# A change to a kernel

A Trainium2 kernel in Tile. Each change is traced through the code before it is run; then its result is given, and at the end why.

## The inputs

From the reference program:

~~~python
D_MODEL = 2048
BATCH = 1
SEQ = 256
DEPTH = 2
HEAD_DIM = 128
N_GROUPS = 4
HEADS_PER_GROUP = D_MODEL // (N_GROUPS * HEAD_DIM)
GROUP_WIDTH = HEADS_PER_GROUP * HEAD_DIM
DIFF_QK_DIM = HEAD_DIM // 2
Q_BLOCK = 128
MOBA_BLOCK = 256
MOBA_TOPK = 3
MOBA_Q_CHUNK = 32
ROPE_THETA = 10000.0
NORM_EPS = 1e-6
DIFF_SUBLN_EPS = 1e-5
FFN_HIDDEN = -(-8 * D_MODEL // (3 * 256)) * 256
SPLIT_SIZES = (GROUP_WIDTH, GROUP_WIDTH, GROUP_WIDTH, HEADS_PER_GROUP,
               GROUP_WIDTH, GROUP_WIDTH, GROUP_WIDTH,
               GROUP_WIDTH, GROUP_WIDTH, GROUP_WIDTH,
               GROUP_WIDTH, GROUP_WIDTH, GROUP_WIDTH)
IN_COLS = sum(SPLIT_SIZES)
kernel_name = 'hybrid_parallel_heads_fox_moba_diff_stickbreak'
_drawn_inputs = setup_inputs
def setup_inputs(seed: int = 0) -> dict:
    key = jax.random.key(seed)
    ks = jax.random.split(key, 16)
    f32 = jnp.float32
    def nrm(k, shape, scale):
        return jax.random.normal(k, shape, f32) * scale
    return {
        'x': nrm(ks[0], (BATCH, SEQ, D_MODEL), 1.0),
        'w_in': nrm(ks[1], (DEPTH, D_MODEL, IN_COLS), D_MODEL ** -0.5),
        'b_fgate': nrm(ks[2], (DEPTH, HEADS_PER_GROUP), 0.1),
        'w_out': nrm(ks[3], (DEPTH, D_MODEL, D_MODEL), D_MODEL ** -0.5),
        'diff_lq1': nrm(ks[4], (DEPTH, DIFF_QK_DIM), 0.1),
        'diff_lk1': nrm(ks[5], (DEPTH, DIFF_QK_DIM), 0.1),
        'diff_lq2': nrm(ks[6], (DEPTH, DIFF_QK_DIM), 0.1),
        'diff_lk2': nrm(ks[7], (DEPTH, DIFF_QK_DIM), 0.1),
        'diff_subln': 1.0 + nrm(ks[8], (DEPTH, HEAD_DIM), 0.02),
        'attn_norm': 1.0 + nrm(ks[9], (DEPTH, D_MODEL), 0.02),
        'w_gate': nrm(ks[10], (DEPTH, D_MODEL, FFN_HIDDEN), D_MODEL ** -0.5),
        'w_up': nrm(ks[11], (DEPTH, D_MODEL, FFN_HIDDEN), D_MODEL ** -0.5),
        'w_down': nrm(ks[12], (DEPTH, FFN_HIDDEN, D_MODEL), FFN_HIDDEN ** -0.5),
        'ffn_norm': 1.0 + nrm(ks[13], (DEPTH, D_MODEL), 0.02),
        'final_norm': 1.0 + nrm(ks[14], (D_MODEL,), 0.02),
    }
def setup_inputs(seed=0):
    import zlib
    import numpy as np
    out = dict(_drawn_inputs(seed))
    spreads = {}
    factors = {'b_fgate': 4.133, 'diff_subln': 5.739, 'ffn_norm': 3.142, 'final_norm': 2.795}
    for name, (base, spread) in spreads.items():
        noise = np.random.default_rng([zlib.crc32(name.encode()), seed]).standard_normal(out[name].shape)
        drawn = base * np.exp(spread * noise) if base else spread * noise
        out[name] = jnp.asarray(drawn.astype(out[name].dtype))
    for name, factor in factors.items():
        out[name] = (out[name] * factor).astype(out[name].dtype)
    return out
~~~

## The kernel

This version passes the check below.

~~~python
import math
from collections import deque
from contextlib import ExitStack
import numpy as np
import concourse.bass as bass
import concourse.tile as tile
from concourse import mybir
from concourse._compat import with_exitstack
F32 = mybir.dt.float32
F32R = mybir.dt.float32r
BF16 = mybir.dt.bfloat16
AF = mybir.ActivationFunctionType
ALU = mybir.AluOpType
AX = mybir.AxisListType.X
PSUM = bass.MemoryType.PSUM
P = 128
D = 2048
S = 256
DEPTH = 2
WARM = 9
NH = 4
HD = 128
GW = NH * HD
NJ = D // P
FFN = 5632
NF = FFN // P
GC = 512
NFC = FFN // GC
EPS = 1e-6
SUB_EPS = 1e-5
NEG = -3.0e38
ORDER = ("diff", "moba", "fox", "sb")
COL0 = {"fox": 0, "moba": 3 * GW + NH, "diff": 6 * GW + NH, "sb": 9 * GW + NH}
FG0 = 3 * GW
HEAD0 = {"fox": 0, "moba": 4, "diff": 8, "sb": 12}
def turned(n):
    return np.arange(n).reshape(n // GC, 4, 4, 32).transpose(0, 2, 1, 3).reshape(-1)
def pair_columns(name, which, hp):
    c0 = COL0[name] + (0 if which == "q" else GW) + hp * 2 * HD
    base = c0 + np.arange(2 * HD).reshape(2, HD)
    if name == "moba":
        h = base.reshape(2, 2, 64)
        return h.transpose(1, 0, 2).reshape(-1)
    if name == "diff":
        h = base.reshape(2, 2, 2, 32)
        return h.transpose(2, 0, 1, 3).reshape(-1)
    return base.reshape(-1)
C_COS = {"moba": 0, "diff": 512}
C_ID = 1024
C_ONE = C_ID + P
C_U = C_ONE + P
C_SL = C_U + P
C_KEEP = C_SL + P
C_TRI = C_KEEP
C_NU = C_TRI + P
C_NONE = C_NU + P
C_MQ = C_NONE + P
C_MK = C_MQ + P
C_ALL = C_MK + P
def constants():
    c = np.zeros((P, C_ALL), np.float32)
    pos = np.arange(S, dtype=np.float32)
    for name, dim in (("moba", HD), ("diff", HD // 2)):
        inv = (1.0 / (np.float32(10000.0) ** (np.arange(0, dim, 2, dtype=np.float32) / np.float32(dim)))).astype(np.float32)
        ang = (pos[:, None] * inv[None, :]).astype(np.float32)
        r = P // (dim // 2)
        c[:, C_COS[name]:C_COS[name] + S] = np.tile(np.cos(ang).T, (r, 1))
        c[:, C_COS[name] + S:C_COS[name] + 2 * S] = np.tile(np.sin(ang).T, (r, 1))
    i = np.arange(P)[:, None]
    j = np.arange(P)[None, :]
    for at, m in ((C_ID, i == j), (C_ONE, i == i + 0 * j), (C_U, i > j), (C_TRI, i <= j), (C_SL, i < j)):
        c[:, at:at + P] = m
    c[:, C_NU:C_NU + P] = -1.0 * (i >= j)
    c[:, C_NONE:C_NONE + P] = -1.0
    c[:, C_MQ:C_MQ + P] = np.where(j > i, NEG, 0.0)
    c[:, C_MK:C_MK + P] = np.where(j <= i, NEG, 0.0)
    return c
V_GA, V_GF, V_WF, V_SUB, V_B, V_LAM = 0, 16, 32, 96, 97, 104
V_LAYER = V_LAM + 4 * 64
V_FIN = DEPTH * V_LAYER
V_ALL = V_FIN + 16
def lay_out(inp):
    pd, pf = turned(D), turned(FFN)
    x_t = np.ascontiguousarray(inp["x"][0].T[pd].reshape(NJ, P, S).transpose(1, 0, 2))
    vec = np.zeros((P, V_ALL), np.float32)
    blocks = np.empty((sum(n for _, _, n in plan()), P, 1024), np.float32)
    at = 0
    def put(w, rows, cols, wide):
        nonlocal at
        m = w[rows][:, cols] if not isinstance(cols, slice) else w[rows, cols]
        k = 1024 // wide
        nb = m.shape[0] // (k * P)
        blocks[at:at + nb] = m.reshape(nb, k, P, wide).transpose(0, 2, 1, 3).reshape(nb, P, 1024)
        at += nb
    for l in range(DEPTH):
        w_in, every = inp["w_in"][l][pd], slice(None)
        v = vec[:, l * V_LAYER:(l + 1) * V_LAYER]
        v[:, V_GA:V_GA + 16] = inp["attn_norm"][l][pd].reshape(16, P).T
        v[:, V_GF:V_GF + 16] = inp["ffn_norm"][l][pd].reshape(16, P).T
        v[:, V_WF:V_WF + 64] = w_in[:, FG0:FG0 + NH].reshape(16, P, NH).transpose(1, 0, 2).reshape(P, 64)
        v[:, V_SUB] = inp["diff_subln"][l]
        v[:, V_B:V_B + NH] = inp["b_fgate"][l]
        for n, name in enumerate(("diff_lq1", "diff_lk1", "diff_lq2", "diff_lk2")):
            v[:, V_LAM + 64 * n:V_LAM + 64 * (n + 1)] = inp[name][l]
        for kind, what, nb in plan():
            if what[0] != l:
                continue
            if kind == "pair":
                put(w_in, every, pair_columns(*what[1:]), 256)
            elif kind == "v":
                c0 = COL0[what[1]] + 2 * GW
                put(w_in, every, slice(c0, c0 + GW), 512)
            elif kind == "out":
                order = np.concatenate([HEAD0[g] * P + np.arange(GW) for g in ORDER])
                put(inp["w_out"][l], order[what[2] * 256:what[2] * 256 + 256], np.arange(what[1] * GC, what[1] * GC + GC), GC)
            elif kind == "ffn":
                c = slice(what[1] * GC, what[1] * GC + GC)
                for n, name in enumerate(("w_gate", "w_up")):
                    blocks[at:at + NJ, :, n * GC:n * GC + GC] = inp[name][l][:, c][pd].reshape(NJ, P, GC)
                at += NJ
            elif kind == "down":
                put(inp["w_down"][l], pf, slice(what[1] * GC, what[1] * GC + GC), GC)
            else:
                put(inp["w_down"][l], pf, pd[what[1] * 256:what[1] * 256 + 256], 256)
    vec[:, V_FIN:V_FIN + 16] = inp["final_norm"][pd].reshape(16, P).T
    return {"x_t": x_t, "vec": vec, "w": blocks, "consts": constants()}
OUT_ORDER = [(0, kb) for kb in range(6)] + [(1, 0), (1, 1), (0, 6), (0, 7)] + [(1, kb) for kb in range(2, 8)]
OUT_ORDER += [(c, kb) for c in range(2, 4) for kb in range(8)]
def plan():
    out = []
    for l in range(DEPTH):
        for g in ORDER:
            pairs = [("pair", (l, g, which, hp), 4) for which in ("q", "k") for hp in range(2)]
            v = [("v", (l, g), 8)]
            out += v + pairs if g == ORDER[0] else pairs + v
        out += [("out", (l, c, kb), 1) for c, kb in OUT_ORDER]
        out += [("ffn", (l, c), NJ) for c in range(NFC)]
        out += [("down", (l, c), NFC * 2) for c in range(3)]
        out += [("last", (l, c), NFC) for c in (6, 7)]
    return out
@with_exitstack
def trunk(ctx: ExitStack, tc: tile.TileContext, x_t, vec, w, consts, y_t):
    nc = tc.nc
    V, A, G, T = nc.vector, nc.scalar, nc.gpsimd, nc.tensor
    cp = ctx.enter_context(tc.tile_pool(name="cp", bufs=1))
    big = ctx.enter_context(tc.tile_pool(name="big", bufs=1))
    wp = ctx.enter_context(tc.tile_pool(name="wp", bufs=3))
    tp = ctx.enter_context(tc.tile_pool(name="tp", bufs=2))
    ps = ctx.enter_context(tc.tile_pool(name="ps", bufs=4, space=PSUM))
    dr = ctx.enter_context(tc.tile_pool(name="dr", bufs=2, space=bass.MemoryType.DRAM))
    ctx.enter_context(tc.manual_schedule())
    n_blocks = sum(n for _, _, n in plan())
    raws, halves = {}, {}
    RAW, SPLIT = 4, 3
    def load(b):
        raws[b] = wp.tile([P, 1024], F32, name=f"raw{b}", tag="raw", bufs=RAW)
        nc.sync.dma_start(raws[b], w[b])
    def split_parts(b, parts=1):
        raw = raws.pop(b)
        hi = wp.tile([P, 1024], F32R, name=f"hi{b}", tag="hi", bufs=SPLIT)
        lo = wp.tile([P, 1024], F32R, name=f"lo{b}", tag="lo", bufs=SPLIT)
        n = 1024 // parts
        for i in range(parts):
            c = slice(i * n, i * n + n)
            A.activation(hi[:, c], raw[:, c], AF.Copy)
            V.tensor_tensor(lo[:, c], raw[:, c], hi[:, c].bitcast(F32), op=ALU.subtract)
            yield
        halves[b] = (hi, lo)
    def split(b):
        for _ in split_parts(b):
            pass
    vecs = cp.tile([P, V_ALL], F32, name="vecs")
    x_all = big.tile([P, NJ, S], F32, name="x_all")
    xs = [x_all[:, j] for j in range(NJ)]
    con = cp.tile([P, C_KEEP], F32, name="con")
    con_in = big.tile([P, C_ALL - C_KEEP], F32, name="con_in", tag="t13")
    nc.scalar.dma_start(vecs[:, :V_GF], vec[:, :V_GF])
    beside = {b: [(x_all[:, 2 * b:2 * b + 2], x_t[:, 2 * b:2 * b + 2])] for b in range(1, NJ // 2)}
    for b, (to, of, c0, c1) in enumerate([(con, consts, C_ID, C_KEEP), (con, consts, 512, C_ID), (con, consts, 0, 512),
                                          (vecs, vec, V_GF, V_ALL)]):
        beside[NJ // 2 + b] = [(to[:, c0:c1], of[:, c0:c1])]
    beside[NJ // 2 + 4] = [(con_in, consts[:, C_KEEP:])]
    raws[0] = wp.tile([P, 1024], F32, name="raw0", tag="raw", bufs=RAW)
    for j in range(2):
        nc.sync.dma_start(xs[j], x_t[:, j])
        nc.sync.dma_start(raws[0][:, j * 512:j * 512 + 512], w[0][:, j * 512:j * 512 + 512])
    loaded, done_split = 1, 0
    def run_ahead(b):
        nonlocal loaded, done_split
        while done_split < min(b + SPLIT, n_blocks):
            while loaded < min(done_split + RAW, n_blocks):
                for to, of in beside.get(loaded, ()):
                    nc.sync.dma_start(to, of)
                load(loaded)
                loaded += 1
            if done_split < NJ // 2:
                parts = split_parts(done_split, 1 if done_split else 2)
                for j in range(2 * done_split, 2 * done_split + 2):
                    halves_of_x(j, vcol(0, V_GA + j))
                    next(parts, None)
                for _ in parts:
                    pass
            else:
                split(done_split)
            done_split += 1
    def cst(at, n=P):
        return con[:, at:at + n]
    ident = cst(C_ID)
    id_bf = cp.tile([P, P], BF16, name="id_bf")
    mq_bf = cp.tile([P, P], BF16, name="mq_bf")
    mk_bf = cp.tile([P, P], BF16, name="mk_bf")
    con_r = cp.tile([P, 4, P], F32R, name="con_r")
    tri_r, nu_r, none_r, one_r = (con_r[:, n] for n in range(4))
    def vcol(l, at, n=1):
        return vecs[:, l * V_LAYER + at:l * V_LAYER + at + n]
    evacs, background, spare = deque(), deque(), deque()
    def step(queue):
        if queue:
            try:
                next(queue[0])
            except StopIteration:
                queue.popleft()
                return step(queue)
    def tick():
        step(evacs)
        step(background)
        step(spare)
    def finish(steps):
        while True:
            try:
                next(steps)
            except StopIteration as e:
                return e.value
    def drain(queue):
        while queue:
            step(queue)
    xh = {}
    state = {}
    def new_norm():
        state["acc"] = tp.tile([P, S], F32, name="acc", tag="acc", bufs=1)
    def square_sum(j):
        if j == 0:
            A.activation(state["acc"], xs[0], AF.Square)
        else:
            sq = tp.tile([P, S], F32, name="sq", tag="sq")
            A.activation(sq, xs[j], AF.Square)
            G.tensor_tensor(state["acc"], state["acc"], sq, op=ALU.add)
    def halves_of_x(j, gain, E=V):
        xh[j] = big.tile([P, 2 * S], F32R, name=f"xh{j}", tag=f"xh{j}")
        A.activation(xh[j][:, :S], xs[j], AF.Copy, scale=gain)
        E.scalar_tensor_tensor(xh[j][:, S:], xs[j], gain, xh[j][:, :S].bitcast(F32), op0=ALU.mult, op1=ALU.subtract)
    def inv_sqrt(out, v, n):
        t = tp.tile([P, 2, 8], F32, name="isq", tag="isq")
        A.activation(t[:, 0, :n], v, AF.Ln)
        A.activation(t[:, 0, :n], t[:, 0, :n], AF.Exp, scale=-0.5)
        V.tensor_tensor(t[:, 1, :n], t[:, 0, :n], t[:, 0, :n], op=ALU.mult)
        V.tensor_tensor(t[:, 1, :n], t[:, 1, :n], v, op=ALU.mult)
        V.tensor_scalar(t[:, 1, :n], t[:, 1, :n], -0.5, 1.5, op0=ALU.mult, op1=ALU.add)
        V.tensor_tensor(out, t[:, 0, :n], t[:, 1, :n], op=ALU.mult)
    def diag_product(cols):
        diag = tp.tile([P, 2, P], F32, name="diag", tag="diag", bufs=1)
        for t in range(2):
            V.tensor_scalar(diag[:, t], ident, cols[:, t:t + 1], None, op0=ALU.mult)
        yield
        pbc = ps.tile([P, 512], F32, name="pbc", tag="at")
        for t in range(2):
            T.matmul(pbc[:, t * P:(t + 1) * P], cst(C_ONE), diag[:, t], start=t == 0, stop=t == 1)
        return pbc
    def norm_steps():
        acc = state["acc"]
        yield
        pst = ps.tile([P, 512], F32, name="pss", tag="at")
        for t in range(2):
            T.matmul(pst[:, t:t + 1], acc[:, t * P:(t + 1) * P], cst(C_ONE, 1), start=t == 0, stop=t == 1)
        yield
        v = tp.tile([P, 2], F32, name="v", tag="nv")
        V.tensor_scalar(v, pst[:, :2], 1.0 / D, EPS, op0=ALU.mult, op1=ALU.add)
        rcol = tp.tile([P, 2], F32, name="rcol", tag="rcol")
        inv_sqrt(rcol, v, 2)
        state["rcol"] = rcol
    def attn_norm_steps(l):
        yield from norm_steps()
        pbc = yield from diag_product(state["rcol"])
        rbc = tp.tile([P, S], F32, name="rbc", tag="rbc", bufs=1)
        A.activation(rbc, pbc[:, :S], AF.Copy)
        state["rbc"] = rbc
        rope = tp.tile([P, 4, S], F32, name="rope", tag="back", bufs=1)
        for n in range(4):
            V.tensor_tensor(rope[:, n], con[:, n * S:(n + 1) * S], rbc, op=ALU.mult)
        state["rope"] = {"moba": (rope[:, 0], rope[:, 1]), "diff": (rope[:, 2], rope[:, 3])}
    block = 0
    def pair_product(src):
        nonlocal block
        out = ps.tile([P, 2, S], F32, name="pp", tag="mm")
        for kb in range(4):
            run_ahead(block)
            hi, lo = halves.pop(block)
            for kk in range(4):
                k = kb * 4 + kk
                xk = src[k]
                for c in range(2):
                    at = kk * 256 + c * P
                    T.matmul(out[:, c], hi[:, at:at + P], xk[:, S:], start=k == 0 and c == 0, stop=False)
                    T.matmul(out[:, c], lo[:, at:at + P], xk[:, :S], start=False, stop=False)
                    T.matmul(out[:, c], hi[:, at:at + P], xk[:, :S], start=False, stop=k == NJ - 1 and c == 1)
            block += 1
            tick()
        return out
    def v_product():
        nonlocal block
        outs = [ps.tile([P, GW], F32, name=f"pv{t}", tag="mm") for t in range(2)]
        for kb in range(8):
            rows_block(x_source, outs, kb, 8)
        return outs
    def x_source(k):
        while k not in xh:
            step(evacs)
        return xh[k]
    def rows_block(source, outs, kb, n_b):
        nonlocal block
        run_ahead(block)
        hi, lo = halves.pop(block)
        for kk in range(2):
            wh, wl = hi[:, kk * GC:(kk + 1) * GC], lo[:, kk * GC:(kk + 1) * GC]
            xk = source(2 * kb + kk)
            first, last = kb == 0 and kk == 0, kb == n_b - 1 and kk == 1
            for t in range(2):
                xhi, xlo = xk[:, t * P:(t + 1) * P], xk[:, S + t * P:S + (t + 1) * P]
                T.matmul(outs[t], xlo, wh, start=first, stop=False)
                T.matmul(outs[t], xhi, wl, start=False, stop=False)
                T.matmul(outs[t], xhi, wh, start=False, stop=last)
        block += 1
        tick()
    def gate_up_product(tag):
        nonlocal block
        outs = [[ps.tile([P, GC], F32, name=f"{n}{t}", tag=tag) for t in range(2)] for n in ("gate", "up")]
        for k in range(NJ):
            run_ahead(block)
            hi, lo = halves.pop(block)
            xk = x_source(k)
            for t in range(2):
                xhi, xlo = xk[:, t * P:(t + 1) * P], xk[:, S + t * P:S + (t + 1) * P]
                for st, wt, first, last in ((xlo, hi, k == 0, False), (xhi, lo, False, False), (xhi, hi, False, k == NJ - 1)):
                    for n in range(2):
                        T.matmul(outs[n][t], st, wt[:, n * GC:(n + 1) * GC], start=first, stop=last)
            block += 1
            tick()
        return outs
    def turn_steps(get):
        tr = tp.tile([P, 2, GC], F32, name="tr", tag="tr", bufs=1)
        for t in range(2):
            V.transpose(tr[:, t], get(t))
        yield
        mem = dr.tile([2, 4, 32, 4, P], F32, name="mem", tag="mem")
        nc.sync.dma_start(mem.rearrange("t i r g n -> (i r) t (g n)"), tr)
        yield
        yield
        back = tp.tile([P, 8, 4, 32], F32, name="back", tag="back", bufs=1)
        for g in range(4):
            nc.sync.dma_start(back[32 * g:32 * g + 32].rearrange("r a k n -> r a (k n)"),
                              mem[:, :, :, g].rearrange("t i r n -> r (t i) n"))
        yield
        yield
        return back.rearrange("p a k n -> p k a n")
    def product(sources, n_b, tags=("mm",), order=None, split_halves=True, done=None):
        nonlocal block
        outs = [None] * len(tags)
        for n, kb in order or [(n, kb) for kb in range(n_b) for n in range(len(tags))]:
            if kb == 0:
                outs[n] = [ps.tile([P, 2 * S], F32, name=f"po{c}", tag=tags[n]) for c in range(2)]
            run_ahead(block)
            hi, lo = halves.pop(block)
            for kk in range(4):
                k = kb * 4 + kk
                xk = sources(k)
                for c in range(2):
                    at = kk * 256 + c * P
                    end = k == 4 * n_b - 1
                    if split_halves:
                        T.matmul(outs[n][c], hi[:, at:at + P], xk, start=k == 0, stop=False)
                        T.matmul(outs[n][c][:, S:], lo[:, at:at + P], xk[:, :S], start=False, stop=end)
                    else:
                        o = outs[n][c][:, :S]
                        T.matmul(o, hi[:, at:at + P], xk[:, S:], start=k == 0, stop=False)
                        T.matmul(o, lo[:, at:at + P], xk[:, :S], start=False, stop=False)
                        T.matmul(o, hi[:, at:at + P], xk[:, :S], start=False, stop=end)
            block += 1
            if done and kb == n_b - 1:
                done(n, outs[n])
            tick()
        return outs
    heads = {}
    def tmp(n, shape, name, dtype=F32):
        return big.tile(shape, dtype, name=name, tag=f"t{n}")
    def rope_pair(name, out, hp, pp):
        cos, sin = state["rope"][name]
        both = tp.tile([P, 2, 2, S], F32, name="mcs", tag="tr", bufs=1)
        mc, ms = both[:, 0], both[:, 1]
        V.tensor_tensor(mc, pp, cos[:, None, :].to_broadcast([P, 2, S]), op=ALU.mult)
        V.tensor_tensor(ms, pp, sin[:, None, :].to_broadcast([P, 2, S]), op=ALU.mult)
        n = 64 if name == "moba" else 32
        yield
        for i in range(P // n):
            if i * n == 64:
                yield
            r = slice(i * n, (i + 1) * n)
            h = 2 * hp + i * n // 64
            to = 0 if name == "moba" else 64 * (i % 2)
            V.tensor_tensor(out[to:to + n, h], mc[r, 0], ms[r, 1], op=ALU.subtract)
            V.tensor_tensor(out[to + n:to + 2 * n, h], mc[r, 1], ms[r, 0], op=ALU.add)
    def plain_pair(out, hp, pp, scale):
        rbc = state["rbc"][:, None, :].to_broadcast([P, 2, S])
        if scale is None:
            V.tensor_tensor(out[:, 2 * hp:2 * hp + 2], pp, rbc, op=ALU.mult)
        else:
            V.scalar_tensor_tensor(out[:, 2 * hp:2 * hp + 2], pp, scale, rbc, op0=ALU.mult, op1=ALU.mult)
        yield
    def softmax_steps(scores, scale, p0, p1, rs, pair_scale=None):
        s0, s1 = scores
        mx = tp.tile([P, 8], F32, name="mx", tag="mx")
        n = 4 // len(s0)
        for i, s in enumerate(s0):
            V.tensor_reduce(mx[:, n * i:n * i + n], s, axis=AX, op=ALU.max, negate=True)
        for i in range(2):
            V.tensor_reduce(mx[:, 4 + 2 * i:6 + 2 * i], s1[i], axis=AX, op=ALU.max, negate=True)
        if scale != 1.0:
            V.tensor_scalar(mx, mx, scale, None, op0=ALU.mult)
        yield
        sums = tp.tile([P, 8], F32, name="sums", tag="sums")
        for u in range(4):
            A.activation(p0[:, u], s0[u // n][:, u % n], AF.Exp, bias=mx[:, u:u + 1], scale=scale, accum_out=sums[:, u:u + 1])
        yield
        for u in range(4):
            A.activation(p1[:, u], s1[u // 2][:, u % 2], AF.Exp, bias=mx[:, 4 + u:5 + u], scale=scale,
                         accum_out=sums[:, 4 + u:5 + u])
        yield
        V.reciprocal(rs, sums)
    def transpose_steps(p0, p1, units, t0, t1):
        a = ps.tile([P, 2, S], F32, name="pta", tag="at")
        b = ps.tile([P, 2, P], F32, name="ptb", tag="at")
        for i, u in enumerate(units):
            T.transpose(a[:, i, :P], p0[:, u], ident)
            T.transpose(a[:, i, P:], p1[:, u, :P], ident)
            T.transpose(b[:, i], p1[:, u, P:], ident)
        yield
        A.activation(t0, a, AF.Copy)
        V.tensor_copy(t1, b)
        yield
    def new_mixed(name, hp):
        i = HEAD0[name] // 2 + hp
        return big.tile([P, 2, 2 * S], F32R, name=f"mix{i}", tag=f"m{i}")
    def mixed_done(name, hp, t):
        for c in range(2):
            heads[HEAD0[name] + 2 * hp + c] = t[:, c]
    def wait_for(ready):
        while "v" not in ready:
            yield
        return ready["v"]
    def pv_steps(name, t0, t1, ready):
        v = yield from wait_for(ready)
        outs = []
        for hp in range(2):
            o = ps.tile([P, 2, S], F32, name="po", tag="at")
            for i in range(2):
                h = 2 * hp + i
                T.matmul(o[:, i], v[:, 0, h * P:(h + 1) * P], t0[:, h], start=i == 0, stop=False)
                T.matmul(o[:, i, P:], v[:, 1, h * P:(h + 1) * P], t1[:, h], start=False, stop=i == 1)
            outs.append(o)
        yield
        for hp, o in enumerate(outs):
            m = new_mixed(name, hp)
            A.activation(m[:, :, :S], o, AF.Copy)
            V.tensor_tensor(m[:, :, S:], o, m[:, :, :S].bitcast(F32), op=ALU.subtract)
            mixed_done(name, hp, m)
        yield
    def gate_steps(l):
        for _ in range(22):
            yield
        acc = big.tile([P, NH, S], F32, name="gacc", tag="m6")
        wf = tp.tile([P, NJ, NH], F32, name="wf", tag="wf", bufs=1)
        V.tensor_tensor(wf, vcol(l, V_WF, 64).rearrange("p (j h) -> p j h", h=NH),
                        vcol(l, V_GA, 16)[:, :, None].to_broadcast([P, NJ, NH]), op=ALU.mult)
        yield
        for j in range(NJ):
            for i in range(2):
                h, g = i, 2 + i
                if j == 0:
                    V.tensor_scalar(acc[:, h], xs[j], wf[:, j, h:h + 1], None, op0=ALU.mult)
                    G.tensor_scalar(acc[:, g], xs[j], wf[:, j, g:g + 1], None, op0=ALU.mult)
                else:
                    V.scalar_tensor_tensor(acc[:, h], xs[j], wf[:, j, h:h + 1], acc[:, h], op0=ALU.mult, op1=ALU.add)
                    t = tp.tile([P, S], F32, name="gt", tag="gt", bufs=1)
                    G.tensor_scalar(t, xs[j], wf[:, j, g:g + 1], None, op0=ALU.mult)
                    G.tensor_tensor(acc[:, g], acc[:, g], t, op=ALU.add)
                yield
        state["gate", l] = acc
    def gate_end_steps(l):
        while ("gate", l) not in state:
            yield
        acc = state["gate", l]
        pf = ps.tile([P, 2, 256], F32, name="pf", tag="at")
        for t in range(2):
            for h in range(NH):
                T.matmul(pf[:, t, h:h + 1], acc[:, h, t * P:(t + 1) * P], cst(C_ONE, 1), start=t == 0 and h == 0,
                         stop=t == 1 and h == NH - 1)
        yield
        f = tp.tile([P, 2, NH], F32, name="f", tag="f", bufs=1)
        e = tp.tile([P, 2, NH], F32, name="e", tag="e", bufs=1)
        for t in range(2):
            V.scalar_tensor_tensor(f[:, t], pf[:, t, :NH], state["rcol"][:, t:t + 1], vcol(l, V_B, NH),
                                   op0=ALU.mult, op1=ALU.add)
        A.activation(e, f, AF.Abs)
        A.activation(e, e, AF.Exp, scale=-1.0)
        A.activation(e, e, AF.Ln, bias=1.0)
        yield
        ls = tp.tile([P, 2, NH], F32, name="ls", tag="ls", bufs=1)
        V.scalar_tensor_tensor(ls, f, 0.0, e, op0=ALU.min, op1=ALU.subtract)
        hi = tp.tile([P, 2, NH], F32R, name="ls_hi", tag="ls_hi", bufs=1)
        V.tensor_copy(hi, ls)
        V.tensor_tensor(ls, ls, hi.bitcast(F32), op=ALU.subtract)
        return hi.bitcast(F32), ls
    def fox_steps(l, q, k, ready):
        ls = yield from gate_end_steps(l)
        p0, p1 = tmp(7, [P, 4, P], "p0"), tmp(6, [P, 4, S], "p1")
        t0, t1 = tmp(10, [P, 4, S], "t0"), tmp(11, [P, 4, P], "t1")
        d0 = tmp(12, [P, 2, NH, P], "d0", F32R)
        d1 = [tmp(t, [P, NH, S], f"d1{t}", F32R) for t in (13, 8)]
        for i in range(2):
            for h in range(NH):
                V.tensor_scalar(d0[:, i, h], cst(C_U), ls[i][:, 0, h:h + 1], None, op0=ALU.mult)
                V.tensor_scalar(d1[i][:, h], cst(C_ONE, S), ls[i][:, 1, h:h + 1], None, op0=ALU.mult)
            yield
        s0 = ps.tile([P, NH, P], F32, name="s0", tag="at")
        for h in range(NH):
            T.matmul(s0[:, h], q[:, h, :P], k[:, h, :P], start=h == 0, stop=False)
        for i in range(2):
            T.matmul(s0, tri_r, d0[:, i], start=False, stop=False)
        for h in range(NH):
            T.matmul(s0[:, h], id_bf, mq_bf, start=False, stop=h == NH - 1)
        yield
        s1 = []
        for n in range(2):
            s = ps.tile([P, 2, S], F32, name=f"s1{n}", tag="at")
            of = slice(2 * n, 2 * n + 2)
            for c in range(2):
                T.matmul(s[:, c], q[:, 2 * n + c, P:], k[:, 2 * n + c], start=c == 0, stop=False)
            for i in range(2):
                T.matmul(s[:, :, :P], one_r, d0[:, i, of], start=False, stop=False)
                T.matmul(s, tri_r, d1[i][:, of], start=False, stop=False)
            for c in range(2):
                T.matmul(s[:, c, P:], id_bf, mq_bf, start=False, stop=c == 1)
            s1.append(s)
            yield
        rs = tp.tile([P, 8], F32, name="rs", tag="rs")
        yield from softmax_steps(([s0], s1), 1.0, p0, p1, rs)
        yield from finish_softmax("fox", p0, p1, rs, t0, t1, ready)
    def finish_softmax(name, p0, p1, rs, t0, t1, ready):
        for u in range(4):
            V.tensor_scalar(p0[:, u], p0[:, u], rs[:, u:u + 1], None, op0=ALU.mult)
            V.tensor_scalar(p1[:, u], p1[:, u], rs[:, 4 + u:5 + u], None, op0=ALU.mult)
        yield
        for hp in range(2):
            yield from transpose_steps(p0, p1, (2 * hp, 2 * hp + 1), t0[:, 2 * hp:2 * hp + 2], t1[:, 2 * hp:2 * hp + 2])
        yield from pv_steps(name, t0, t1, ready)
    def moba_steps(l, q, k, ready):
        p0, p1 = tmp(7, [P, 4, P], "p0"), tmp(6, [P, 4, S], "p1")
        t0, t1 = tmp(10, [P, 4, S], "t0"), tmp(11, [P, 4, P], "t1")
        scores = yield from score_steps([(q[:, h], k[:, h]) for h in range(NH)], 1)
        rs = tp.tile([P, 8], F32, name="rs", tag="rs")
        yield from softmax_steps(scores, HD ** -0.5, p0, p1, rs)
        yield from finish_softmax("moba", p0, p1, rs, t0, t1, ready)
    def score_steps(units, banks):
        n = 4 // banks
        s0 = [ps.tile([P, n, P], F32, name=f"s0{i}", tag="at") for i in range(banks)]
        for c in range(n):
            for i in range(banks):
                qu, ku = units[n * i + c]
                T.matmul(s0[i][:, c], qu[:, :P], ku[:, :P], start=c == 0, stop=False)
        for c in range(n):
            for i in range(banks):
                T.matmul(s0[i][:, c], id_bf, mq_bf, start=False, stop=c == n - 1)
        yield
        s1 = [ps.tile([P, 2, S], F32, name=f"s1{i}", tag="at") for i in range(2)]
        for c in range(2):
            for i in range(2):
                qu, ku = units[2 * i + c]
                T.matmul(s1[i][:, c], qu[:, P:], ku, start=c == 0, stop=False)
        for c in range(2):
            for i in range(2):
                T.matmul(s1[i][:, c, P:], id_bf, mq_bf, start=False, stop=c == 1)
        yield
        return s0, s1
    def diff_steps(l, q, k, ready):
        t0, t1 = tmp(10, [P, 4, S], "t0"), tmp(11, [P, 4, P], "t1")
        nlam = state["nlam", l]
        for hp in range(2):
            p0, p1 = tmp(7 + 2 * hp, [P, 4, P], f"p0{hp}"), tmp(6 + 2 * hp, [P, 4, S], f"p1{hp}")
            units = [(q[s * 64:(s + 1) * 64, h], k[s * 64:(s + 1) * 64, h]) for s in range(2) for h in (2 * hp, 2 * hp + 1)]
            scores = yield from score_steps(units, 2)
            rs = tp.tile([P, 8], F32, name="rs", tag="rs")
            yield from softmax_steps(scores, (HD // 2) ** -0.5, p0, p1, rs)
            second = rs.rearrange("p (t s h) -> p t s h", t=2, s=2)[:, :, 1]
            V.tensor_scalar(second, second, nlam, None, op0=ALU.mult)
            for i in range(2):
                for pt, o in ((p0, 0), (p1, 4)):
                    V.tensor_scalar(pt[:, i], pt[:, i], rs[:, o + i:o + i + 1], None, op0=ALU.mult)
                    V.scalar_tensor_tensor(pt[:, i], pt[:, 2 + i], rs[:, o + 2 + i:o + 3 + i], pt[:, i],
                                           op0=ALU.mult, op1=ALU.add)
            yield
            yield
            yield from transpose_steps(p0, p1, (0, 1), t0[:, 2 * hp:2 * hp + 2], t1[:, 2 * hp:2 * hp + 2])
        v = yield from wait_for(ready)
        os_ = tmp(12, [P, 2, NH, P], "os")
        sq = tmp(13, [P, 2, NH, P], "osq")
        ss = tp.tile([P, 2, NH], F32, name="ss", tag="ss")
        po = []
        for t in range(2):
            o = ps.tile([P, NH, P], F32, name=f"on{t}", tag="at")
            for h in range(NH):
                vh = [v[:, c, h * P:(h + 1) * P] for c in range(2)]
                T.matmul(o[:, h], t0[:, h, t * P:(t + 1) * P], vh[0], start=h == 0, stop=t == 0 and h == NH - 1)
                if t:
                    T.matmul(o[:, h], t1[:, h], vh[1], start=False, stop=h == NH - 1)
            po.append(o)
        yield
        for t in range(2):
            A.activation(sq[:, t], po[t], AF.Square)
            V.tensor_reduce(ss[:, t], sq[:, t], axis=AX, op=ALU.add)
        yield
        V.tensor_scalar(ss, ss, 1.0 / HD, SUB_EPS, op0=ALU.mult, op1=ALU.add)
        ro = tp.tile([P, 2, NH], F32, name="ro", tag="ro")
        inv_sqrt(ro.rearrange("p t h -> p (t h)"), ss.rearrange("p t h -> p (t h)"), 8)
        yield
        for t in range(2):
            V.tensor_tensor(os_[:, t], po[t], ro[:, t, :, None].to_broadcast([P, NH, P]), op=ALU.mult)
        yield
        gs = state["gsub", l]
        for hp in range(2):
            o = ps.tile([P, 2, S], F32, name="ot", tag="at")
            for i in range(2):
                for t in range(2):
                    T.transpose(o[:, i, t * P:(t + 1) * P], os_[:, t, 2 * hp + i], ident)
            m = new_mixed("diff", hp)
            yield
            A.activation(m[:, :, :S], o, AF.Copy, scale=gs)
            V.scalar_tensor_tensor(m[:, :, S:], o, gs, m[:, :, :S].bitcast(F32), op0=ALU.mult, op1=ALU.subtract)
            mixed_done("diff", hp, m)
            yield
    def sb_steps(l, q, k, ready):
        e0, e1 = tmp(6, [P, 4, S], "e0"), tmp(7, [P, 4, P], "e1")
        n0, n1 = tmp(8, [P, 4, S], "n0"), tmp(9, [P, 4, P], "n1")
        t0, t1 = tmp(10, [P, 4, S], "t0"), tmp(11, [P, 4, P], "t1")
        z0 = []
        for i in range(2):
            z = ps.tile([P, 2, S], F32, name=f"z{i}", tag="at")
            for c in range(2):
                h = 2 * i + c
                T.matmul(z[:, c], k[:, h, :P], q[:, h], start=c == 0, stop=c == 1)
            z0.append(z)
        z1 = ps.tile([P, 4, P], F32, name="z1", tag="at")
        for h in range(NH):
            T.matmul(z1[:, h], k[:, h, P:], q[:, h, P:], start=h == 0, stop=h == NH - 1)
        yield
        for i in range(2):
            A.activation(e0[:, 2 * i:2 * i + 2], z0[i], AF.Abs)
        A.activation(e1, z1, AF.Abs)
        yield
        A.activation(e0, e0, AF.Exp, scale=-1.0)
        A.activation(e1, e1, AF.Exp, scale=-1.0)
        yield
        A.activation(e0, e0, AF.Ln, bias=1.0)
        A.activation(e1, e1, AF.Ln, bias=1.0)
        yield
        for i in range(2):
            V.scalar_tensor_tensor(n0[:, 2 * i:2 * i + 2], z0[i], 0.0, e0[:, 2 * i:2 * i + 2], op0=ALU.max, op1=ALU.add)
        V.scalar_tensor_tensor(n1, z1, 0.0, e1, op0=ALU.max, op1=ALU.add)
        strict = cst(C_SL)[:, None, :].to_broadcast([P, NH, P])
        V.tensor_tensor(n0[:, :, :P], n0[:, :, :P], strict, op=ALU.mult)
        V.tensor_tensor(n1, n1, strict, op=ALU.mult)
        yield
        h0, h1 = tmp(12, [P, 4, S], "h0", F32R), tmp(13, [P, 4, P], "h1", F32R)
        l0, l1 = tmp(6, [P, 4, S], "l0", F32R), tmp(7, [P, 4, P], "l1", F32R)
        for hi, lo, full in ((h0, l0, n0), (h1, l1, n1)):
            A.activation(hi, full, AF.Copy)
            V.tensor_tensor(lo, full, hi.bitcast(F32), op=ALU.subtract)
        yield
        yield
        for i in range(2):
            of = slice(2 * i, 2 * i + 2)
            for a, b in ((h0, h1), (l0, l1)):
                T.matmul(z0[i], nu_r, a[:, of], start=False, stop=False, skip_group_check=True)
                T.matmul(z0[i][:, :, P:], none_r, b[:, of], start=False, stop=False, skip_group_check=True)
            for c in range(2):
                T.matmul(z0[i][:, c, :P], id_bf, mk_bf, start=False, stop=c == 1, skip_group_check=True)
        for b in (h1, l1):
            T.matmul(z1, nu_r, b, start=False, stop=False, skip_group_check=True)
        for h in range(NH):
            T.matmul(z1[:, h], id_bf, mk_bf, start=False, stop=h == NH - 1, skip_group_check=True)
        yield
        for i in range(2):
            A.activation(t0[:, 2 * i:2 * i + 2], z0[i], AF.Exp)
        A.activation(t1, z1, AF.Exp)
        yield
        yield from pv_steps("sb", t0, t1, ready)
    STEPS = {"fox": fox_steps, "moba": moba_steps, "diff": diff_steps, "sb": sb_steps}
    def setup_steps():
        while loaded < 16:
            yield
        V.tensor_copy(id_bf, ident)
        V.tensor_copy(mq_bf, con_in[:, C_MQ - C_KEEP:C_MQ - C_KEEP + P])
        V.tensor_copy(mk_bf, con_in[:, C_MK - C_KEEP:C_MK - C_KEEP + P])
        A.activation(con_r[:, :3], con_in[:, :3 * P].rearrange("p (n c) -> p n c", n=3), AF.Copy)
        A.activation(one_r, cst(C_ONE), AF.Copy)
        yield
        e = tp.tile([P, DEPTH, 2], F32, name="le", tag="le", bufs=1)
        for l in range(DEPTH):
            lv = vcol(l, V_LAM, 256).rearrange("p (a b d) -> p a b d", a=2, b=2)
            pr = tp.tile([P, 2, 64], F32, name="pr", tag="pr", bufs=1)
            V.tensor_tensor(pr, lv[:, :, 0], lv[:, :, 1], op=ALU.mult)
            V.tensor_reduce(e[:, l], pr, axis=AX, op=ALU.add)
        yield
        A.activation(e, e, AF.Exp)
        yield
        for l in range(DEPTH):
            init = 0.8 - 0.6 * math.exp(-0.3 * l)
            nl = cp.tile([P, 1], F32, name=f"nlam{l}")
            V.tensor_tensor(nl, e[:, l, 1:2], e[:, l, 0:1], op=ALU.subtract)
            V.tensor_scalar(nl, nl, -init, None, op0=ALU.add)
            state["nlam", l] = nl
            gs = cp.tile([P, 1], F32, name=f"gsub{l}")
            V.tensor_scalar(gs, vcol(l, V_SUB), 1.0 - init, None, op0=ALU.mult)
            state["gsub", l] = gs
        yield
    def first_squares():
        for j in range(NJ):
            square_sum(j)
            if j % 2:
                yield
    def attention(l):
        if l == 0:
            evacs.append(first_squares())
        evacs.append(attn_norm_steps(l))
        for n, name in enumerate(ORDER):
            at = 3 * (n % 2)
            qk = {"q": tmp(at, [P, NH, S], "q"), "k": tmp(at + 1, [P, NH, S], "k")}
            vt = tmp(at + 2, [P, 2, GW], "v")
            ready = {}
            def v_part():
                outs = v_product()
                if n:
                    drain(evacs)
                evacs.append(v_steps(vt, outs, ready))
                if n:
                    drain(evacs)
            def pairs():
                for which in ("q", "k"):
                    for hp in range(2):
                        pp = pair_product(xh)
                        if name in ("moba", "diff"):
                            evacs.append(rope_pair(name, qk[which], hp, pp))
                        else:
                            evacs.append(plain_pair(qk[which], hp, pp, HD ** -0.5 if which == "q" else None))
                evacs.append(mark(ready))
            if n == 0:
                if l == 0:
                    background.append(setup_steps())
                spare.append(gate_steps(l))
                v_part()
                pairs()
                background.append(group_steps(l, name, qk, ready))
            else:
                pairs()
                background.append(group_steps(l, name, qk, ready))
                v_part()
    def v_steps(vt, outs, ready):
        for t in range(2):
            A.activation(vt[:, t], outs[t], AF.Copy, scale=state["rcol"][:, t:t + 1])
        ready["v"] = vt
        yield
    def mark(ready):
        ready["qk"] = True
        yield
    def group_steps(l, name, qk, ready):
        while "qk" not in ready:
            yield
        yield from STEPS[name](l, qk["q"], qk["k"], ready)
    def add_to_x(c, po, gain):
        def use(j):
            if gain is not None:
                halves_of_x(j, gain(j))
            square_sum(j)
            if gain is None:
                A.activation(xs[j], xs[j], AF.Copy, scale=vecs[:, V_FIN + j:V_FIN + j + 1])
        for i in range(2):
            j = 2 * c + i
            t = tp.tile([P, S], F32, name="xt", tag="g")
            V.tensor_tensor(t, xs[j], po[i][:, S:], op=ALU.add)
            V.tensor_tensor(xs[j], t, po[i][:, :S], op=ALU.add)
            if i:
                use(j - 1)
            yield
        use(2 * c + 1)
        yield
    def add_turned(n, outs, gain):
        new = yield from turn_steps(lambda t: outs[t])
        of = x_all[:, 4 * n:4 * n + 4].rearrange("p k (a n) -> p k a n", n=32)
        V.tensor_tensor(of, of, new, op=ALU.add)
        for j in range(4 * n, 4 * n + 4):
            if gain is not None:
                halves_of_x(j, gain(j))
            square_sum(j)
            if gain is None:
                A.activation(xs[j], xs[j], AF.Copy, scale=vecs[:, V_FIN + j:V_FIN + j + 1])
            if j % 2:
                yield
    def out_projection(l):
        order = [HEAD0[g] + h for g in ORDER for h in range(NH)]
        new_norm()
        xh.clear()
        def source(k):
            if order[k] not in heads:
                drain(background)
            return heads[order[k]]
        outs = {}
        for n, kb in OUT_ORDER:
            if kb == 0:
                outs[n] = [ps.tile([P, GC], F32, name=f"po{t}", tag="mm") for t in range(2)]
            rows_block(source, outs[n], kb, 8)
            if kb == 7:
                evacs.append(add_turned(n, outs[n], lambda j: vcol(l, V_GF + j)))
        heads.clear()
    def ffn(l):
        act = {}
        def act_steps(c, gates, ups):
            mul = []
            for t in range(2):
                r = state["rcol"][:, t:t + 1]
                g = tp.tile([P, GC], F32, name="g", tag="g")
                A.activation(g, gates[t], AF.Silu, scale=r)
                V.scalar_tensor_tensor(g, ups[t], r, g, op0=ALU.mult, op1=ALU.mult)
                mul.append(g)
            yield
            new = yield from turn_steps(lambda t: mul[t])
            for i in range(2):
                n = 2 * c + i
                a = big.tile([P, 2, 2 * S], F32R, name=f"act{n}", tag=f"m{n}" if n < 8 else f"t{n - 8}")
                ah, al = (a[:, :, h * S:(h + 1) * S].rearrange("p k (a n) -> p k a n", n=32) for h in range(2))
                A.activation(ah, new[:, 2 * i:2 * i + 2], AF.Copy)
                V.tensor_tensor(al, new[:, 2 * i:2 * i + 2], ah.bitcast(F32), op=ALU.subtract)
                for k in range(2):
                    act[2 * n + k] = a[:, k]
                yield
        def source(k):
            while k not in act:
                step(evacs)
            return act[k]
        evacs.append(norm_steps())
        for c in range(NFC):
            evacs.append(act_steps(c, *gate_up_product(("mm", "at")[c % 2])))
        new_norm()
        xh.clear()
        last = l + 1 == DEPTH
        gain = None if last else lambda j: vcol(l + 1, V_GA + j)
        for n in range(3):
            outs = [ps.tile([P, GC], F32, name=f"po{t}", tag="mm") for t in range(2)]
            for kb in range(NF // 2):
                rows_block(source, outs, kb, NF // 2)
            evacs.append(add_turned(n, outs, gain))
        if last:
            A.activation(tp.tile([P, 1], F32, name="pre", tag="pre", bufs=1), cst(C_ONE, 1), AF.Sqrt)
        evacs.append(add_to_x(6, product(source, 11)[0], gain))
        if last:
            final_norm(product(source, 11, split_halves=False)[0])
        else:
            evacs.append(add_to_x(7, product(source, 11)[0], gain))
    def final_norm(po):
        drain(evacs)
        sums = ps.tile([P, 2], F32, name="sums_ps", tag="at")
        def add(sq, first, last):
            for t in range(2):
                T.matmul(sums[:, t:t + 1], sq[:, t * P:(t + 1) * P], cst(C_ONE, 1), start=first and t == 0,
                         stop=last and t == 1)
        add(state["acc"], True, False)
        for i in range(2):
            j = NJ - 2 + i
            V.tensor_tensor(xs[j], xs[j], po[i][:, :S], op=ALU.add)
            sq = tp.tile([P, S], F32, name="sq", tag="sq")
            A.activation(sq, xs[j], AF.Square)
            add(sq, False, i == 1)
        v = tp.tile([P, 2], F32, name="v", tag="nv")
        V.tensor_scalar(v, sums, 1.0 / D, EPS, op0=ALU.mult, op1=ALU.add)
        r = tp.tile([P, 2, 2], F32, name="rf", tag="rf", bufs=1)
        A.activation(r[:, 0], v, AF.Sqrt)
        for j in range(NJ - 2, NJ):
            A.activation(xs[j], xs[j], AF.Copy, scale=vecs[:, V_FIN + j:V_FIN + j + 1])
        V.reciprocal(r[:, 0], r[:, 0])
        V.tensor_tensor(r[:, 1], r[:, 0], r[:, 0], op=ALU.mult)
        V.scalar_tensor_tensor(r[:, 1], r[:, 1], -0.5, v, op0=ALU.mult, op1=ALU.mult)
        V.scalar_tensor_tensor(r[:, 0], r[:, 1], 1.5, r[:, 0], op0=ALU.add, op1=ALU.mult)
        pbc = finish(diag_product(r[:, 0]))
        rbc = tp.tile([P, S], F32, name="rbc", tag="rbc", bufs=1)
        A.activation(rbc, pbc[:, :S], AF.Copy)
        at = 0
        for n in (1, 1, 2, 2, 2, 2, 1, 1):
            for j in range(at, at + n):
                V.tensor_tensor(xs[j], xs[j], pbc[:, :S], op=ALU.mult)
            nc.sync.dma_start(y_t[:, at:at + n], x_all[:, at:at + n])
            at += n
        for j in range(at, NJ, 2):
            for i in range(2):
                G.tensor_tensor(xs[j + i], xs[j + i], rbc, op=ALU.mult)
            nc.scalar.dma_start(y_t[:, j:j + 2], x_all[:, j:j + 2])
    zero = tp.tile([P, 2 * S], BF16, name="zero", tag="g")
    pre = tp.tile([P, 1], F32, name="pre", tag="pre", bufs=1)
    G.memset(pre, 0.0)
    A.activation(pre, pre, AF.Copy)
    V.memset(zero, 0.0)
    pz = ps.tile([P, 2 * S], F32, name="pz", tag="at")
    for n in range(WARM):
        T.matmul(pz, zero[:, :P], zero, start=n == 0, stop=n == WARM - 1)
    new_norm()
    for l in range(DEPTH):
        attention(l)
        out_projection(l)
        ffn(l)
def kernel(**inputs):
    import concourse.bacc as bacc
    from concourse.bass_utils import run_bass_kernel_spmd
    nc = bacc.Bacc("TRN2", target_bir_lowering=False, num_devices=1)
    arrays = lay_out({k: np.asarray(v) for k, v in inputs.items()})
    args = [nc.dram_tensor(n, a.shape, F32, kind="ExternalInput").ap() for n, a in arrays.items()]
    y = nc.dram_tensor("y_t", (P, NJ, S), F32, kind="ExternalOutput").ap()
    with tile.TileContext(nc) as tc:
        trunk(tc, *args, y)
    r = run_bass_kernel_spmd(nc, [arrays], core_ids=[0])
    got = r.results[0]["y_t"]
    out = np.empty((S, D), np.float32)
    out[:, turned(D)] = got.transpose(1, 0, 2).reshape(D, S).T
    return out[None]
~~~

## The check

Each version is built for the chip and then run in the instruction-level simulator with its race detector on. The run must end, and the outputs must be finite and agree with the reference within bounds. A version can fail by a data race, a semaphore race, a deadlock, NaN or inf, wrong values, a read of memory that it has not written, or a refusal by the build. The simulator fills memory that was never written with NaN and refuses most reads of bytes that still belong to an earlier tile. Tile gives a tile its slot at its first write; tiles of one tag take their slots in the order in which the code first writes them, while other ready work may be reordered; a deadlock over slots is found when the kernel is built.

## Change 1, to the kernel above

~~~diff
--- before.py
+++ after.py
@@ -856,7 +856,7 @@
             return act[k]
         evacs.append(norm_steps())
         for c in range(NFC):
-            evacs.append(act_steps(c, *gate_up_product(("mm", "at")[c % 2])))
+            evacs.append(act_steps(c, *gate_up_product(("at", "mm")[c % 2])))
         new_norm()
         xh.clear()
         last = l + 1 == DEPTH
~~~

### Trace

1. The diff has one hunk with one line, in `ffn`. `gate_up_product(("mm", "at")[c % 2])` becomes `("at", "mm")[c % 2]`. It alters only the pool tag of the four PSUM tiles `gate0, gate1, up0, up1` of each chunk c. Chunks 0, 2, ..., 10 now take "at", and chunks 1, 3, ..., 9 take "mm". Shapes, flags and indices stay.

2. Space: `ps` has `bufs=4`, and its tags are "mm" and "at". Each tile is at most [P, 512] F32 = 2 KiB, one bank, so there are 4 + 4 = 8 banks. This matches the eight banks of PSUM in the Trainium skill's page "PSUM — Partial Sum Buffer". The total is unchanged, so the build has no space reason to refuse.

3. Chunk 0 in `gate_up_product("at")`: at k = 0, `run_ahead(block)` runs, then `x_source(0)`, then twelve matmuls with `start=first` true for the first product of each tile. All four tiles are first written at k = 0, so all four "at" slots are taken there. They are last written at k = 15 and are read only in `act_steps`.

4. Question: who else uses "at" while chunk 0 is open? Just before the loop stands `evacs.append(norm_steps())`. Its body makes `pst = ps.tile([P, 512], F32, name="pss", tag="at")` and writes it with `T.matmul(pst[:, t:t + 1], acc..., cst(C_ONE, 1), ...)`. The question becomes whether that write comes before or after chunk 0's k = 0 matmuls.

5. The queue `evacs` on entry to `ffn`: `OUT_ORDER` ends with (3, 0) to (3, 7). `add_turned(2)` was appended after (2, 7). It has 7 yields: one after the transposes, two after the first DMA, two after the `back` DMAs, and two in the j loop. `add_turned(0)` gets six ticks before `add_turned(1)` is appended, then its seventh step. `add_turned(1)` reaches its seventh step by (2, 7). The first tick of n = 3 ends it and starts `add_turned(2)`, which reaches step 7 at (3, 6) and ends at (3, 7). `add_turned(3)` is then appended, so the queue is [add_turned(3), norm_steps].

6. Does `x_source(0)` drive the queue before the first matmul? It steps only `while k not in xh`. `add_turned(0)` has already called `halves_of_x(0, ...)`, so xh[0] exists and nothing is stepped. The k = 0 matmuls are therefore written before any step of `norm_steps`.

7. Middle trips: the ticks of k = 0 to 6 run steps 1 to 7 of `add_turned(3)`. The tick at k = 7 ends it and runs `norm_steps` to its first yield. The tick at k = 8 reaches the `pst` matmul. This is a fifth live tile of tag "at" with four slots, all held by gate0, gate1, up0 and up1.

8. Could earlier "at" tiles supply a slot? There are only four slots for the tag, and chunk 0's tiles occupy every one of them. Leftover tiles of the attention phase can only delay k = 0; their readers were written before `ffn` is entered.

9. What frees one of the four? Each is released after its last reader. The readers are `A.activation(g, gates[t], AF.Silu, scale=r)` and `V.scalar_tensor_tensor(g, ups[t], r, g, ...)`, where `r = state["rcol"][:, t:t + 1]`. That `rcol` comes from `inv_sqrt(rcol, v, 2)`, where v is computed from `pst[:, :2]`. So pst needs a slot from chunk 0, chunk 0's release needs rcol, and rcol needs pst. The cycle is closed by data alone.

10. Does reordering of ready work break the cycle? First writes within a tag keep code order, so pst cannot move ahead of gate0. TensorE order adds a second cycle: the pst matmul is written ahead of the matmuls of k = 9 to 15, and the kernel's `tc.manual_schedule()` keeps TensorE's matmuls in the order written.

11. Under the old tags, chunk 0 sat in "mm" and left "at" for pst; that separation is what the swap removes. At the other end, chunk 10 now uses "at" while the down products take "mm" for po0 and po1. Chunk 9's "mm" tiles are read by its own `act_steps`, so no further cycle shows there. `final_norm` drains `evacs` before it takes "at".

12. Weighing: no illegal operand and no new unwritten read appears. The slot cycle is met in layer 0 on every schedule, and it precedes any value question. The forecast is a deadlock over the "at" slots between the `pss` tile and chunk 0's gate and up tiles, found when the kernel is built.

Verdict before the run: it deadlocks (chance of passing: 2 in 100).

### Result

The version deadlocked.

~~~text
DeadlockException: Deadlock detected!
Tile pss_4368 (needed by I-4369, InstMatmult from kernel.py::274) is waiting for a slot of tag 'at' of pool 'ps' (bufs=4); all of that tag's slots are held by gate0_4167, gate1_4168, up0_4169, up1_4170.
Tile raw144_4417 (needed by I-4418, InstDMACopy from kernel.py::157) is waiting for a slot of tag 'raw' of pool 'wp' (bufs=4); all of that tag's slots are held by raw140_4332, raw141_4350, raw142_4371, raw143_4399.
If the tiles on a line above must be live at the same time, raise bufs= for their tag or give some of them another tag.
  line 933, in kernel: with tile.TileContext(nc) as tc:
~~~

## Trying a fix

Step 9 found this cycle: `pss_4368`, needed by I-4369, waits for an "at" slot while `gate0_4167`, `gate1_4168`, `up0_4169` and `up1_4170` hold all four, and their readers need its result. The `raw144_4417` line follows from the stalled products. The norm's tile needs the other tag.

~~~diff
--- before.py
+++ after.py
@@ -267,8 +267,8 @@
             T.matmul(pbc[:, t * P:(t + 1) * P], cst(C_ONE), diag[:, t], start=t == 0, stop=t == 1)
         return pbc
-    def norm_steps():
+    def norm_steps(tag="at"):
         acc = state["acc"]
         yield
-        pst = ps.tile([P, 512], F32, name="pss", tag="at")
+        pst = ps.tile([P, 512], F32, name="pss", tag=tag)
         for t in range(2):
             T.matmul(pst[:, t:t + 1], acc[:, t * P:(t + 1) * P], cst(C_ONE, 1), start=t == 0, stop=t == 1)
@@ -855,5 +855,5 @@
                 step(evacs)
             return act[k]
-        evacs.append(norm_steps())
+        evacs.append(norm_steps("mm"))
         for c in range(NFC):
             evacs.append(act_steps(c, *gate_up_product(("at", "mm")[c % 2])))
~~~

At k = 8 of chunk 0 the "mm" tag holds at most `po0` and `po1` of the last projections, whose transposes are already written, so `pss` gets a slot. Its reader is written at k = 9, before chunk 1 claims four "mm" slots. The attention norm keeps "at", where chunk 10's readers precede it. PSUM stays at 4 + 4 = 8 banks. The remaining risk is a later slot order that the first deadlock hid; none shows in the recount. Chance of passing: 94 in 100.

The patched version passed the check.

The run confirms the cure for the check; the patched version was not run on a chip. It moves only the tag of `pss` in `ffn`, keeps the swapped chunk tags and adds no wider ordering. Chunk 1's first products now share "mm" with `pss`, as they shared "at" before the change, so no part of the change is given up. `final_norm` drains `evacs` before it takes "at" and needs no mending.

## Why change 1 failed

The deciding rule is the check's: Tile gives a tile its slot at its first write, and first writes within a tag keep code order. The slots of a tag therefore may not all be held by tiles whose own readers need the waiting tile's result. In the original passing kernel `norm_steps` also used "at", but chunk 0 was in "mm", so no tile whose readers wait for `rcol` held an "at" slot when `pss` needed one. Chunk 1 took "at" only after `pss` and its reader.

On a chip. The build stops while the instructions are being ordered, so no program exists and nothing reaches a chip.

The trace in hindsight. Steps 4 to 9 decided it, by the real cause. Step 7's count is borne out: the ids put `pss` between raw141 and raw142, and `run_ahead` loads raw142 at k = 9. The holders named agree with step 8: no leftover attention tile has a slot. The raw144 wait was not foreseen; it is a consequence, since the split of raw140 needs hi and lo slots that the matmuls of k = 9, behind the `pss` matmul, would free. Step 11's view that chunk 10 in "at" brings no further cycle is supported by the patched version, which keeps that order of tags.

To carry over. When a change moves PSUM tiles to another tag, list every tile of that tag first written while they are live, those of queued generators included. Check whether the readers that free the slots need a value computed from such a tile.
